# Fused multiply and tanh-GELU with hand-placed semaphores: the y loads and the last x load move to the gpsimd DMA queue

A Trainium2 kernel in Tile, reviewed for correctness before it was run.

## The reference

~~~python
import numpy as np
def setup_inputs():
    batch, dim = 1024, 4096
    return {
        "x": np.random.randn(batch, dim).astype(np.float32),
        "y": np.random.randn(batch, dim).astype(np.float32),
    }
def reference(x: np.ndarray, y: np.ndarray) -> np.ndarray:
    z = x * y
    return (0.5 * z * (1 + np.tanh(np.sqrt(2 / np.pi) * (z + 0.044715 * z ** 3)))).astype(np.float32)
import numpy as _np_drawn
_drawn = setup_inputs
def setup_inputs():
    _np_drawn.random.seed(50398192)
    return _drawn()
~~~

## The kernel before

This version passed the check below.

~~~python
from contextlib import ExitStack
import concourse.bass as bass
import concourse.tile as tile
from concourse import bass_utils, mybir
from concourse._compat import with_exitstack
F32 = mybir.dt.float32
GELU = mybir.ActivationFunctionType.Gelu_apprx_tanh
PIECES = [(0, 1280), (1280, 17664), (17664, 32768)]
Y_LOADS = [(1280, 17664, 4056), (17664, 32768, 0), (0, 1280, 15104)]
Y_FREE = [0, 3, 4]
STEPS = [[4096] * 4, [2048] * 7 + [768], [1280]]
STORES = [(1280, 17664), (17664, 32768), (0, 1280)]
Y_BUF = 20440
def _hoist(nc, issued):
    here = nc.cur_bb.bb.instructions
    first = nc.main_func.blocks[0].instructions
    for ins in issued:
        del here[next(k for k, i in enumerate(here) if i is ins or i.name == ins.name)]
    engine = issued[0].engine
    at = next(
        k
        for k, i in enumerate(first)
        if i.engine == engine and type(i).__name__ == "InstDrain"
    )
    first[at:at] = issued
@with_exitstack
def kernel_body(
    ctx: ExitStack,
    tc: tile.TileContext,
    x: bass.AP,
    y: bass.AP,
    out: bass.AP,
):
    nc = tc.nc
    P = nc.NUM_PARTITIONS
    def columns(t, a, b):
        flat = t.flatten_outer_dims().rearrange("r c -> (r c)")
        pa, pb = next(q for q in PIECES if q[0] <= a and b <= q[1])
        return flat[P * pa : P * pb].rearrange("(p c) -> p c", p=P)[:, a - pa : b - pa]
    tc.close()
    tc.compile()
    xs = nc.alloc_sbuf_tensor("xs", [P, PIECES[-1][1]], F32).ap()
    ys = nc.alloc_sbuf_tensor("ys", [P, Y_BUF], F32).ap()
    sem_x = [nc.alloc_semaphore(f"sem_x{i}") for i in range(len(PIECES))]
    sem_y = [nc.alloc_semaphore(f"sem_y{i}") for i in range(len(Y_LOADS))]
    sem_mul = nc.alloc_semaphore("sem_mul")
    sem_act = nc.alloc_semaphore("sem_act")
    sem_o = [nc.alloc_semaphore(f"sem_o{i}") for i in range(len(STORES))]
    def load_x(i, engine=nc.sync):
        a, b = PIECES[i]
        return engine.dma_start(out=xs[:, a:b], in_=columns(x, a, b)).then_inc(sem_x[i], 16)
    def load_y(i):
        a, b, r = Y_LOADS[i]
        return nc.sync.dma_start(
            out=ys[:, r : r + b - a], in_=columns(y, a, b)
        ).then_inc(sem_y[i], 16)
    _hoist(nc, [load_x(0).ins])
    _hoist(nc, [load_x(1, nc.scalar).ins])
    nc.sync.wait_ge(sem_x[0], 16)
    load_y(0)
    load_x(2)
    for i in range(1, len(Y_LOADS)):
        if Y_FREE[i]:
            nc.sync.wait_ge(sem_mul, Y_FREE[i])
        load_y(i)
    nc.scalar.wait_ge(sem_x[0], 16)
    n = 0
    done = {}
    for i, (a, b, r) in enumerate(Y_LOADS):
        for j, (xa, xb) in enumerate(PIECES):
            if xa <= a < xb:
                nc.vector.wait_ge(sem_x[j], 16)
        nc.vector.wait_ge(sem_y[i], 16)
        c = a
        for w in STEPS[i]:
            nc.vector.tensor_mul(
                out=xs[:, c : c + w],
                in0=xs[:, c : c + w],
                in1=ys[:, r + c - a : r + c - a + w],
            ).then_inc(sem_mul, 1)
            n += 1
            done[c + w] = n
            nc.scalar.wait_ge(sem_mul, n)
            nc.scalar.activation(
                out=xs[:, c : c + w], in_=xs[:, c : c + w], func=GELU
            ).then_inc(sem_act, 1)
            c += w
    for i, (a, b) in enumerate(STORES):
        if i == 0:
            nc.sync.wait_ge(sem_y[-2], 16)
        nc.sync.wait_ge(sem_act, done[b])
        nc.sync.dma_start(out=columns(out, a, b), in_=xs[:, a:b]).then_inc(sem_o[i], 16)
    for i in range(len(STORES) - 1):
        nc.sync.wait_ge(sem_o[i], 16)
    nums = sorted(s.num for s in [*sem_x, *sem_y, *sem_o[:-1], sem_mul, sem_act])
    assert nums == list(range(nums[0], nums[-1] + 1))
    nc.sync.sem_clear(range(nums[0], nums[-1] + 1))
    nc.sync.wait_ge(sem_o[-1], 16).then_inc(sem_o[-1], -16)
_INS = ['x', 'y']
_OUTS = [((1024, 4096), 'float32')]
def kernel(**inputs):
    import numpy as _np
    import concourse.bacc as _bacc
    import concourse.tile as _tile
    from concourse import mybir as _mybir
    from concourse.bass_utils import run_bass_kernel_spmd as _run
    nc = _bacc.Bacc("TRN2", target_bir_lowering=False, num_devices=1)
    arrays, args = {}, []
    for name in _INS:
        a = _np.ascontiguousarray(inputs[name])
        if a.dtype.kind in "iu":
            a = a.astype(_np.int64)
        arrays[f"in_{name}_dram"] = a
        args.append(nc.dram_tensor(f"in_{name}_dram", a.shape, _mybir.dt.from_np(a.dtype), kind="ExternalInput").ap())
    for i, (shape, dtype) in enumerate(_OUTS):
        dt = _mybir.dt.from_np(_np.dtype(dtype))
        args.append(nc.dram_tensor(f"out_{i}_dram", shape, dt, kind="ExternalOutput").ap())
    with _tile.TileContext(nc) as tc:
        kernel_body(tc, *args)
    r = _run(nc, [arrays], core_ids=[0])
    got = tuple(r.results[0][f"out_{i}_dram"] for i in range(len(_OUTS)))
    return got[0]
~~~

## The change

The kernel computes gelu(x*y) over 128 partitions of 32768 fp32 columns, keeping all of x in SBUF and streaming y through one buffer whose space is used again. The change issues the three y loads and the last x piece from gpsimd, together with the waits that guard reuse of the y buffer. The sync queue then holds only the first x load, the stores and the closing semaphore clear, so stores no longer queue behind the waits for free y space.

~~~diff
--- before.py
+++ after.py
@@ -50,19 +50,19 @@
         a, b = PIECES[i]
         return engine.dma_start(out=xs[:, a:b], in_=columns(x, a, b)).then_inc(sem_x[i], 16)
     def load_y(i):
         a, b, r = Y_LOADS[i]
-        return nc.sync.dma_start(
+        return nc.gpsimd.dma_start(
             out=ys[:, r : r + b - a], in_=columns(y, a, b)
         ).then_inc(sem_y[i], 16)
     _hoist(nc, [load_x(0).ins])
     _hoist(nc, [load_x(1, nc.scalar).ins])
-    nc.sync.wait_ge(sem_x[0], 16)
+    nc.gpsimd.wait_ge(sem_x[0], 16)
     load_y(0)
-    load_x(2)
+    load_x(2, nc.gpsimd)
     for i in range(1, len(Y_LOADS)):
         if Y_FREE[i]:
-            nc.sync.wait_ge(sem_mul, Y_FREE[i])
+            nc.gpsimd.wait_ge(sem_mul, Y_FREE[i])
         load_y(i)
     nc.scalar.wait_ge(sem_x[0], 16)
     n = 0
     done = {}
~~~

## The check

The check is the build for the chip, then a run in the instruction-level simulator with its race detector on. The run must end, and the outputs must be finite and agree with the reference within bounds. The ways it can end:

A. it passes
B. a data race: two accesses to the same memory (SBUF, PSUM or DRAM) that nothing orders, a PSUM bank conflict among them
C. a semaphore race: a wait that different increments can meet, or an increment or clear that is not ordered with a wait and can change what the wait sees
D. deadlock or hang: instructions wait on each other for ever, whether the build finds the cycle, the simulator stops, or the run times out
E. NaN or inf turns up in an output or on the way
F. wrong values: finite, but they differ from the reference by more than the check allows
G. a read of memory that was never written or still holds another tile's data, or an access out of bounds
H. the build refuses the kernel: no space, an operand or instruction that the hardware rules do not allow, or a check of the builder such as low-precision accumulation
I. the chip stops the program with an error

## The review, before the run

**Reuse of `ys` (highest risk).** Load 0 fills `ys[4056:20440]`, load 1 fills `ys[0:15104]` and load 2 fills `ys[15104:16384]`.
- Load 1 overlaps the first 11048 columns of load 0. Three multiplies of 4096 consume 12288, and `nc.gpsimd.wait_ge(sem_mul, Y_FREE[i])` waits for 3.
- Load 2 overlaps load 0's columns 11048 to 12328. Three multiplies are 40 columns short, and the wait is for 4, which covers all 16384.
- Loads 1 and 2 touch at 15104 without overlap.
- The guards moved to the engine that issues the loads. A wait left on sync would have guarded nothing.

**`xs`.** Each piece has its own semaphore.
- The vector engine waits on the matching `sem_x[j]` before it multiplies. Piece 2 now comes from `load_x(2, nc.gpsimd)` and still increments `sem_x[2]` by 16.
- Each in-place activation follows `nc.scalar.wait_ge(sem_mul, n)`.
- The stores wait for `done[17664]`=4, `done[32768]`=12 and `done[1280]`=13. `sem_act` reaches 13 in order on one engine.

**Semaphore counts.** Every load and store semaphore is incremented by one DMA only, by 16, and is waited on at 16. No wait can be met by a different transfer. `sem_mul` counts 4+8+1=13 from the vector engine alone.

**The closing clear (least trusted place).** `nc.sync.sem_clear(...)` covers `sem_x[0]` and `sem_mul`, which gpsimd now waits on. Sync no longer performs those waits itself, so their order before the clear must come through other engines. The chain is:
- gpsimd passes its waits for 3 and 4, then issues `load_y(2)`.
- That DMA completes `sem_y[2]`, which the vector engine waits on before multiply 13.
- Scalar waits for `sem_mul` 13, and activation 13 raises `sem_act` to 13.
- Sync waits for 13 before the last store, which precedes the clear.

All gpsimd waits lie ahead of `load_y(2)` in its program order, so the chain covers each one. It depends on a DMA inheriting its issuer's order, which the `ys` reuse check needs as well. The waits of vector and scalar reach the clear by the same tail. `sem_o[0]` and `sem_o[1]` are waited on by sync, and `sem_o[2]` is excluded from the clear.

**Deadlock.** gpsimd first needs `sem_x[0]`, raised by the hoisted sync load. It then issues `load_y(0)` and `load_x(2)` with no further wait. The first four multiplies need only `sem_x[1]` (the hoisted scalar load) and `sem_y[0]`, so `sem_mul` reaches 4 with nothing from sync beyond the hoisted load. Sync's wait on `sem_y[-2]` is met by load 1, which needs nothing from sync beyond the hoisted load. There is no cycle.

**Space and the software descriptor path.** `xs` takes 131072 bytes per partition and `ys` 81760, together 212832. The SBUF page of the Trainium skill gives about 208 KiB after the descriptor scratch, so they just fit and the scratch that gpsimd DMAs need is not overlaid. These allocations are unchanged. The four gpsimd DMAs have 128 contiguous rows each, at most 16384*4 = 65536 bytes, so descriptors are few. A row of the same size already passed on the hardware queues. There is no cast or transpose, and the DMA page of the Trainium skill allows plain copies from gpsimd. The exact 64 KiB row on the software path is the only build doubt.

**Hoisting.** `_hoist` still moves only the sync and scalar loads. The gpsimd instructions stay after the preamble in program order.

**Values and bounds.** The `columns` slices and tile ranges are unchanged, every column of `xs` is loaded and every output column is stored. The multiply and `Gelu_apprx_tanh` are the same. A Vector `tensor_mul` may delay descriptor generation on the shared port, which costs time only.

Chances: A 90%, B 2%, C 3%, D 2%, E 0.3%, F 0.7%, G 0.5%, H 1%, I 0.5%.

Forecast: A

## The result

The version passed the check. It also gave the right result on a Trainium2 chip.

## An earlier try

An earlier version of this change failed with a semaphore race:

~~~text
SemaphoreRace: SP (I-139) waits for semaphore $104 sem_y1 >= 4, which can be met part-way through SP (I-89) (incremented it to 16): on hardware the wait may pass before all of it has landed.
~~~

From that version to this one:

~~~diff
--- before.py
+++ after.py
@@ -51,17 +51,17 @@
         return engine.dma_start(out=xs[:, a:b], in_=columns(x, a, b)).then_inc(sem_x[i], 16)
     def load_y(i):
         a, b, r = Y_LOADS[i]
-        return nc.sync.dma_start(
+        return nc.gpsimd.dma_start(
             out=ys[:, r : r + b - a], in_=columns(y, a, b)
         ).then_inc(sem_y[i], 16)
     _hoist(nc, [load_x(0).ins])
     _hoist(nc, [load_x(1, nc.scalar).ins])
-    nc.sync.wait_ge(sem_x[0], 16)
+    nc.gpsimd.wait_ge(sem_x[0], 16)
     load_y(0)
-    load_x(2)
+    load_x(2, nc.gpsimd)
     for i in range(1, len(Y_LOADS)):
         if Y_FREE[i]:
-            nc.sync.wait_ge(sem_mul, Y_FREE[i])
+            nc.gpsimd.wait_ge(sem_mul, Y_FREE[i])
         load_y(i)
     nc.scalar.wait_ge(sem_x[0], 16)
     n = 0
@@ -87,7 +87,7 @@
             c += w
     for i, (a, b) in enumerate(STORES):
         if i == 0:
-            nc.sync.wait_ge(sem_y[-2], 4)
+            nc.sync.wait_ge(sem_y[-2], 16)
         nc.sync.wait_ge(sem_act, done[b])
         nc.sync.dma_start(out=columns(out, a, b), in_=xs[:, a:b]).then_inc(sem_o[i], 16)
     for i in range(len(STORES) - 1):
~~~

## Which parts matter

Each of these was run through the same check:

- the change without its part at lines 54 to 54 (from `return nc.sync.dma_start(`) of the kernel before: failed with a data race ("RaceCondition: Single-core race (core 0) / WRITE(ys) without proper synchronization with prior op WRITE(ys) that updates sem_y0 to 16, but this WRITE only waited on sem_y0 >= 0. Both are SDMA packets (numbered per (queue, engine) ring, over the whole run, in the order their producers registered them): prior is packets on HWDGE queue of SP (qSPDynamicHW) engines 0,1,2,3,4,5,6,7,8,9,10,11,12,13,14,15 (#1 on engine 0); current is packets on HWDGE queue of SP (qSPDynamicHW) engines 0,1,2,3,4,5,6,7,8,9,10,11,12,13,14,15 (#2 on engine 0): same ring (engine 0),")
- the change without its part at lines 59 to 64 (from `nc.sync.wait_ge(sem_x[0], 16)`) of the kernel before: failed with a data race ("RaceCondition: Single-core race (core 0) / WRITE(ys) without proper synchronization with prior op WRITE(ys) that updates sem_y0 to 16, but this WRITE only waited on sem_y0 >= 0. Both are SDMA packets (numbered per (queue, engine) ring, over the whole run, in the order their producers registered them): prior is packets on SWDGE queue 0 (qPoolDynamic) engines 0,1,2,3,4,5,6,7,8,9,10,11,12,13,14,15 (#0 on engine 0); current is packets on SWDGE queue 0 (qPoolDynamic) engines 0,1,2,3,4,5,6,7,8,9,10,11,12,13,14,15 (#1 on engine 0): same ring (engine 0), but no ")

## Why

**What the change had to keep.** The `ys` buffer is written three times with overlaps, so each later load must be issued by an engine that is already ordered after the multiplies that read the overlapped columns. The version passes because the loads and their waits moved to gpsimd together.

**Load 1 over load 0.** Load 0 fills `ys[4056:20440]` and load 1 fills `ys[0:15104]`, so they share the first 11048 columns of load 0. Three multiplies of 4096 read 12288 columns, and `nc.gpsimd.wait_ge(sem_mul, Y_FREE[i])` waits for 3. The first multiply itself follows `nc.vector.wait_ge(sem_y[i], 16)`, so a count of 3 also proves that load 0 has landed. One wait therefore orders both the write after write and the write after read. A count of 2 would leave 2856 shared columns unread (not run).

**Load 2.** It fills `ys[15104:16384]`, load 0's columns 11048 to 12328. Three multiplies stop at 12288, 40 columns short. The entry 4 in `Y_FREE` covers all of load 0. A 3 there would let the load overwrite columns that the fourth multiply has yet to read (not run).

**The two runs with a part left out.**
- With the y loads back on sync and the waits on gpsimd, the check failed with a race between two writes of `ys`. The prior one takes `sem_y0` to 16, and the later one "only waited on sem_y0 >= 0". Both were on the SP hardware queue.
- With the y loads on gpsimd and the waits back on sync (with `load_x(2)`), the same pair raced on the software queue, `qPoolDynamic`.

A wait on one engine does not by itself hold back a DMA that another engine issues. In both runs the two writes shared a ring, and that did not order them either.

**The wait before the first store.** The earlier try had `nc.sync.wait_ge(sem_y[-2], 4)`, and here `sem_y[-2]` is `sem_y1`. The tool refused it because a count of 4 can be met part-way through one load. By the printed diffs, the kernel before differs from that try only in having 16 there, and it passed with its loads still on sync. So the full count is enough to cure that fault without the change of queue. The first store reads only `xs`, which `nc.sync.wait_ge(sem_act, done[b])` guards with 4, so this wait appears to pace the store rather than protect data. The check judges a partial count all the same. A count of 4 with the loads on gpsimd is not run.

**The closing clear.** Sync clears `sem_x[0]` and `sem_mul`, which gpsimd now waits on. gpsimd's waits precede `load_y(2)`; that load raises `sem_y[2]`; the thirteenth multiply waits for it; the thirteenth activation follows; sync waits for `sem_act` at 13 before the last store and the clear. A gpsimd wait placed after `load_y(2)` would fall outside this chain (not run).

**No deadlock.** The first four multiplies need `load_y(0)` and the scalar-issued piece of `x`, neither of which waits on sync's stores. `sem_mul` can therefore reach 4 and release both later loads.

**What stays open.** The second run restored three things together: the wait on `sem_x[0]`, the queue of `load_x(2)` and the wait on `sem_mul`. The race it reported is on `ys`, which points to the wait on `sem_mul`. Nothing shows that the other two matter for correctness; by the code, `sem_x[0]` guards no byte of `ys`. No run tested the clear or the space margin separately.

## On a chip

The chip gave the right result. What that does not show is timing: whether gpsimd prepares its descriptors as promptly while the vector engine multiplies. The Trainium skill's SBUF page says a two-input `tensor_tensor` takes only the read interface of the shared port pair and infers that descriptor generation needs the write interface. No timing of this kernel is shown.

## The review in hindsight

The forecast of A was right. The deciding step was the reuse count for `ys` together with "The guards moved to the engine that issues the loads. A wait left on sync would have guarded nothing." The second run with a part left out is that slip exactly, and it failed with a race on `ys`. The first is its mirror image.

The review also stated that every DMA semaphore is "waited on at 16", which is the point on which the earlier try failed. The tracing of the closing clear was sound, and no report contradicts it.

One remark was loose: "A Vector `tensor_mul` may delay descriptor generation on the shared port". These multiplies are fp32 with two SBUF inputs, a form with no 2-port mode. The inference cited above is that they hold only the read interface, while descriptor generation needs the write one. The remark was confined to time and did not affect the forecast.

## What to carry to other kernels

When DMAs move to another engine's queue, move the waits that guard the bytes they read and write to that engine too; both half-moves here raced on the reused buffer, even though the two writes shared a ring. Wait for a DMA's full semaphore increment even where the wait seems only to pace work, because the check refuses a count that can be met part-way. Then trace again how the engine that clears the semaphores at the end is ordered after every wait that moved away from it.
